# Layer with recurrent, sparse-attention, delta-rule, cross-attention and feed-forward parts

A Trainium2 kernel in raw Bass, and a series of changes to it. Each change is traced through the code, then its result is given.

The kernel keeps activations feature-major, as 128-partition chunks of 256 tokens, in two large SBUF buffers, `z` and `W`, whose chunks are reused under many names. Weights stream through four ring slots, ordered by `w_landed` and `w_used`, and matmul results go to the PSUM banks `G` and `M`. Every engine runs its own program with its own `Fori` loops, and counting semaphores alone order the engines against each other. Attention handles two heads per turn: GpSimd stages operands, TensorE multiplies, VectorE and ScalarE do the softmax, and ScalarE copies each head out and raises `a_ev`. A loop of four turns then runs the delta-rule heads in pairs, interleaved on TensorE with gated branch projections, and `d["y"]` counts its finished turns.

## The inputs

The reference program's inputs, by name, type and shape:

~~~text
x: float32 [1, 256, 2048]
mem: float32 [1, 256, 2048]
ln_mix: float32 [1, 2048]
w_in: float32 [1, 2048, 13144]
conv_a_w: float32 [1, 4, 1024]
conv_a_b: float32 [1, 1024]
lru_wa: float32 [1, 8, 128, 128]
lru_ba: float32 [1, 1024]
lru_wx: float32 [1, 8, 128, 128]
lru_bx: float32 [1, 1024]
lru_lambda: float32 [1, 1024]
dsa_q_norm: float32 [1, 512]
dsa_w_uq: float32 [1, 512, 8, 128]
dsa_w_uqi: float32 [1, 512, 8, 64]
dsa_kv_norm: float32 [1, 256]
dsa_w_uk: float32 [1, 256, 8, 128]
dsa_w_uv: float32 [1, 256, 8, 128]
gdn_conv_w: float32 [1, 4, 3072]
gdn_a_log: float32 [1, 8]
gdn_dt_bias: float32 [1, 8]
gdn_o_norm: float32 [1, 128]
p_a: float32 [1, 1024, 2048]
p_b: float32 [1, 1024, 2048]
p_c: float32 [1, 1024, 2048]
w_o: float32 [1, 2048, 2048]
ln_mem: float32 [1, 2048]
mem_norm: float32 [1, 2048]
x_wq: float32 [1, 2048, 512]
x_wkv: float32 [1, 2048, 1024]
x_wo: float32 [1, 512, 2048]
ln_ffn: float32 [1, 2048]
ffn_w_up: float32 [1, 2048, 11264]
ffn_conv_w: float32 [1, 3, 11264]
ffn_w_down: float32 [1, 5632, 2048]
ln_f: float32 [2048]
~~~

## The kernel

This version passes the check below. Parts that the changes do not touch are left out, as marked.

~~~python
from contextlib import ExitStack
import numpy as np
import concourse.bass as bass
from concourse import mybir
F32 = mybir.dt.float32
ALU = mybir.AluOpType
ACT = mybir.ActivationFunctionType
AX = mybir.AxisListType
P = 128
T = 256
NT = T // P
D = 2048
KC = D // P
N_MEM = 256
EPS = 1e-6
LRU_CH = 8
LRU_C = 8.0
QR, KVR = 4, 2
HEADS = 8
IDX_DIM = 64
TOPK = min(256, T // 4)
XHEADS = 4
FF_CH = 44
DOWN_BLOCKS = 22
LEVELS = 7
WSLOTS = 4
NEG = -1.0e30
TAKEN = -float(2.0 ** 127)
Z_GZ, Z_AGATE, Z_AX, Z_CQ, Z_CKV, Z_KIDX, Z_SMALL, Z_Q, Z_K, Z_V = 0, 8, 16, 24, 28, 30, 31, 32, 40, 48
Z_CH = 56
Z_FLAT = 32
C_ID, C_ONE, C_TRI, C_MASK = 0, 128, 256, 384
C_NEG = C_MASK + LEVELS * P
C_EPS = C_NEG + NT * T
C_N = C_EPS + 8
PARAMS = [("ln_mix", 16), ("mem_norm", 16), ("ln_mem", 16), ("ln_ffn", 16), ("ln_f", 16),
# ... lines 37 to 43 left out
P_N = _at
R_MEM = 0
R_IN = R_MEM + 8 // WSLOTS
R_DSA = R_IN + Z_CH // WSLOTS
R_AB = R_DSA + 8 // WSLOTS
R_C = R_AB + 48 // WSLOTS
R_WO = R_C + 24 // WSLOTS
R_X = R_WO + KC // WSLOTS
R_UP = R_X + 8 // WSLOTS
R_DOWN = R_UP + 2 * FF_CH // WSLOTS
def build(nc, dr, out):
    ctx = ExitStack()
    with ctx:
        def sb(name, shape):
            return ctx.enter_context(nc.sbuf_tensor(name, shape, F32))
        def sem(name):
            return ctx.enter_context(nc.semaphore(name))
# ... lines 61 to 63 left out
        hT = sb("hT", [P, KC, T])
        mem_k = sb("mem_k", [P, XHEADS, N_MEM])
        mem_v = sb("mem_v", [P, NT, XHEADS * P])
        z = sb("z", [P, Z_CH, T])
        W = sb("W", [P, 56, T])
        wring = [sb(f"wring{s}", [P, DOWN_BLOCKS * P]) for s in range(WSLOTS)]
        tiny = sb("tiny", [P, 640])
        G = [ctx.enter_context(nc.psum_tensor(f"G{i}", [P, 512], F32)) for i in range(2)]
        M = [ctx.enter_context(nc.psum_tensor(f"M{i}", [P, 512], F32)) for i in range(6)]
        ident = consts[:, C_ID:C_ID + P]
        ones = consts[:, C_ONE:C_ONE + P]
        tri = consts[:, C_TRI:C_TRI + P]
        negmask = consts[:, C_NEG:C_NEG + NT * T].rearrange("p (m t) -> p m t", m=NT)
        eps = consts[:, C_EPS:C_EPS + 1]
        def level_mask(l):
            return consts[:, C_MASK + l * P:C_MASK + (l + 1) * P]
        def col(name, c):
            return prm[:, bass.ds(PCOL[name] + c, 1)]
        def flat(ap):
            return ap.rearrange("p c t -> p (c t)")
        def wide(lo, hi):
            return flat(W[:, lo:hi, :])
        sq = W[:, 0:KC, :]
        rt = wide(16, 17)
        mem_in, mem_h = z[:, 0:KC, :], z[:, KC:2 * KC, :]
        ctmp = [wide(40, 41), wide(41, 42)]
        xc, lr, li, la, lt = (W[:, 8 * i:8 * i + 8, :] for i in range(5))
        dsq, drt = W[:, 42:48, :], wide(48, 50)
        qF, kF, qiF = W[:, 0:8, :], W[:, 8:16, :], W[:, 24:28, :]
        vT = wide(16, 24).rearrange("p (m n) -> p m n", m=NT)
        score = W[:, 28:30, :]
        rl = [wide(30, 31), wide(31, 32)]
        sbias = W[:, 32:34, :]
        att_s = [W[:, 34:36, :], W[:, 36:38, :]]
        att_pT = [W[:, 38:40, :], W[:, 40:42, :]]
        att_q = [wide(42, 43), wide(43, 44)]
        att_v = [wide(44, 45).rearrange("p (m n) -> p m n", m=NT), wide(45, 46).rearrange("p (m n) -> p m n", m=NT)]
        yB = W[:, 48:56, :]
        xqF = W[:, 0:4, :]
        yX = W[:, 48:52, :]
        yA = z[:, Z_AGATE:Z_AGATE + 8, :]
        yC = z[:, Z_GZ:Z_GZ + 8, :]
        merged = z[:, 16:32, :]
        ff = z[:, 0:FF_CH, :]
        def quad(ap):
            return ap.rearrange("p (q n) -> p q n", q=4)
        g_sq, g_rt = wide(0, 4), wide(4, 8)
        g_ug, g_db = wide(0, 2), wide(2, 4)
        g_bd, g_at = wide(0, 2), wide(2, 4)
        g_dec, g_qk = wide(4, 6), wide(6, 8)
        g_q2, g_k2, g_v2 = wide(8, 10), wide(10, 12), wide(12, 14)
        g_eg, g_vt = wide(14, 16), wide(16, 18)
        g_kt, g_ktail = wide(18, 19), wide(19, 20)
        g_kw, g_qd = wide(20, 22), wide(22, 24)
        EBUF = 4
        g_e = [wide(24 + 2 * i, 26 + 2 * i) for i in range(EBUF)]
        sg, gt = wide(32, 34), wide(34, 36)
        g_t, g_tt, g_ms, g_tb = wide(38, 40), wide(40, 42), wide(42, 44), wide(44, 46)
        g_v0, g_s, g_r, g_v1 = wide(46, 47), wide(47, 48), wide(36, 37), wide(37, 38)
        g_osq, g_ort = wide(24, 26), wide(26, 28)
        _t = [0]
        def small(n):
            _t[0] += n
            return tiny[:, _t[0] - n:_t[0]]
        tokc = small(64).rearrange("p (m n) -> p m n", m=NT)
        widx = small(16).rearrange("p (m n) -> p m n", m=NT)
        beta = small(16)
        gdec = small(16)
        gcum = small(16)
        sp_x, sp_e, sp_s, sp_z, sp_p = (small(24) for _ in range(5))
        sp = small(24)
        ea = small(8)
        lam_n, lam_p = small(8), small(8)
        top8 = small(16).rearrange("p (m n) -> p m n", m=NT)
        amax = [small(2), small(2)]
        asum = [small(2), small(2)]
        w_landed = [sem(f"w_landed{s}") for s in range(WSLOTS)]
        w_used = [sem(f"w_used{s}") for s in range(WSLOTS)]
        const_in, x_in, mem_loaded = sem("const_in"), sem("x_in"), sem("mem_loaded")
        n_sq, n_ss, n_rt, n_h = sem("n_sq"), sem("n_ss"), sem("n_rt"), sem("n_h")
# ... lines 144 to 154 left out
        idx_mm, idx_relu, idx_acc, sel_done = sem("idx_mm"), sem("idx_relu"), sem("idx_acc"), sem("sel_done")
        a_stage, a_mm, a_max, a_exp, a_p, a_tr, a_pt, a_o, a_ev = (sem(n) for n in
            ("a_stage", "a_mm", "a_max", "a_exp", "a_p", "a_tr", "a_pt", "a_o", "a_ev"))
        d = {n: sem("d_" + n) for n in (
            "sq", "ss", "rt", "v2", "rank1", "qk", "bc", "vtr", "prod", "diff", "dec", "vt", "at", "kt",
# ... lines 160 to 168 left out
        def dyn(ap, i, n=1):
            return ap[:, bass.ds(i, n), :].rearrange("p c t -> p (c t)")
        @block.sync
        def _(sp_eng):
            def load(s, r, src, cols):
                sp_eng.wait_ge(w_used[s], r)
                sp_eng.dma_start(wring[s][:, 0:cols], src).then_inc(w_landed[s], 16)
            def job(name, i):
                return dr[name][bass.ds(i, 1)].rearrange("a p c -> p (a c)")
# ... lines 178 to 225 left out
        def _(pe):
            def landed(s, r):
                pe.wait_ge(w_landed[s], (r + 1) * 16)
            def norm_sums(n):
                pe.wait_ge(n_sq, 4 * n + 4)
                for c in range(KC):
                    q = pe.matmul(M[0][:, 0:T], ones, sq[:, c, :], start=c == 0, stop=c == KC - 1)
                q.then_inc(n_ss, 1)
            def chunk(dst, s, first, count, rhs, step=P):
                for k in range(count):
                    q = pe.matmul(dst, wring[s][:, (first + k) * P:(first + k + 1) * P], rhs(k),
                                  start=k == 0, stop=k == count - 1)
                return q
# ... lines 239 to 267 left out
            for c in range(QR):
                pe.matmul(M[0][:, 0:T], ones, dsq[:, c, :], start=c == 0, stop=c == QR - 1)
            for c in range(KVR):
                q = pe.matmul(M[0][:, T:2 * T], ones, dsq[:, QR + c, :], start=c == 0, stop=c == KVR - 1)
            q.then_inc(lat_ss, 1)
            pe.wait_ge(memv_ev, 2)
# ... lines 274 to 277 left out
            for m in range(NT):
                q = pe.matmul(M[2][:, m * 8:(m + 1) * 8], tri, gdec[:, m * 8:(m + 1) * 8], start=True, stop=True)
            q.then_inc(gcum_mm, 1)
            pe.wait_ge(xconv, LRU_CH)
            for j in range(2 * LRU_CH):
# ... lines 283 to 286 left out
                if j >= 3:
                    pe.wait_ge(lru_sig, j - 2)
                q = pe.matmul(bank[:, 0:T], wring[s][:, c * P:(c + 1) * P], xc[:, c, :], start=True, stop=True)
                q.then_inc(lru_mm, 1)
                if c == LRU_CH - 1:
# ... lines 292 to 296 left out
            def proj_bank():
                if e >= 4:
                    pe.wait_ge(prj_ev, e - 3)
                return M[e % 4]
# ... lines 301 to 325 left out
            for m in range(NT):
                for h in range(HEADS):
                    e = m * HEADS + h
                    if e >= 4:
                        pe.wait_ge(idx_relu, e - 3)
                    o = IDX_DIM * (h % 2)
                    pe.matmul(M[e % 4][:, 0:T], qiF[o:o + IDX_DIM, h // 2, m * P:(m + 1) * P],
                              z[o:o + IDX_DIM, Z_KIDX, :], start=True, stop=True).then_inc(idx_mm, 1)
            def attention(first, pairs, keys):
                with pe.Fori(0, pairs) as i:
                    n = i * 2 + first
                    for u in range(2):
                        pe.wait_ge(a_stage, n + (u + 1))
                        pe.wait_ge(a_max, n + u + 1)
                        for m in range(NT):
                            q = pe.matmul(M[u][:, m * T:(m + 1) * T], att_q[u][:, m * P:(m + 1) * P],
                                          dyn(keys, i * 2 + u), start=True, stop=True)
                        q.then_inc(a_mm, 1)
                    for u in range(2):
                        pe.wait_ge(a_p, n + (u + 1))
                        for m in range(NT):
                            for k in range(NT):
                                q = pe.transpose(M[2 + u][:, k * T + m * P:k * T + (m + 1) * P],
                                                 att_s[u][:, m, k * P:(k + 1) * P], ident)
                        q.then_inc(a_tr, 1)
                    for u in range(2):
                        pe.wait_ge(a_pt, n + (u + 1))
                        for k in range(NT):
                            q = pe.matmul(M[4 + u][:, 0:T], att_v[u][:, k, :], att_pT[u][:, k, :],
                                          start=k == 0, stop=k == NT - 1)
                        q.then_inc(a_o, 1)
            pe.wait_ge(idx_relu, 2 * HEADS)
            attention(0, HEADS // 2, kF)
            y_of = {0: yA, 1: yB, 2: yC}
            def branch(n, slot0, base, r0, y, lo, hi):
                for b in range(lo, hi):
                    i = min(b // 16, 2)
                    s, r = (slot0 + i) % WSLOTS, r0 + (slot0 + i) // WSLOTS
                    if b == 0:
                        pe.wait_ge(b_exp, n + base + 1)
                    if b == 32:
                        pe.wait_ge(b_sum, n + base + 1)
                    if b in (0, 16, 32):
                        landed(s, r)
                    if b < 32:
                        k = b % 16
                        q = pe.matmul(G[0][:, i * T:(i + 1) * T], wring[s][:, k * P:(k + 1) * P], hT[:, k, :],
                                      start=k == 0, stop=k == 15)
                    else:
                        c, k = (b - 32) // 8, b % 8
                        q = pe.matmul(G[1][:, c * T:(c + 1) * T], wring[s][:, (c * 8 + k) * P:(c * 8 + k + 1) * P],
                                      y[:, k, :], start=k == 0, stop=k == 7)
                    if b in (15, 31, 47):
                        q.then_inc(w_used[s], 1)
                    if b == 31:
                        pe.drain().then_inc(b_gate, 1)
                    if b == 47:
                        pe.drain().then_inc(b_proj, 1)
            pe.wait_ge(a_ev, HEADS)
            pe.wait_ge(lru_done, 1)
            with pe.Fori(0, HEADS // 2) as it:
                def unit(j, lo, hi):
                    branch(it * 4, 3 * j, j, R_AB + it * 3, y_of[j // 2], lo, hi)
                pe.wait_ge(d["sq"], it + 1)
                for i in range(2):
                    q = pe.matmul(M[3 * i][:], ones, g_sq[:, i * 512:(i + 1) * 512], start=True, stop=True)
                q.then_inc(d["ss"], 1)
                pe.wait_ge(d["v2"], it + 1)
                for p in range(4):
                    q = pe.transpose(M[2][:, p * P:(p + 1) * P], g_v2[:, p * P:(p + 1) * P], ident)
                q.then_inc(d["vtr"], 1)
                unit(0, 0, 10)
                pe.wait_ge(d["rank1"], it + 1)
                pe.matmul(M[3][:], ones, g_ug, start=True, stop=True)
                pe.matmul(M[4][:], ones, g_db, start=True, stop=True).then_inc(d["bc"], 1)
                unit(0, 10, 18)
                pe.wait_ge(d["qk"], it + 1)
                for u in range(2):
                    pe.transpose(M[5][:, u * P:(u + 1) * P], g_k2[:, 2 * u * P:(2 * u + 1) * P], ident)
                for p in range(4):
                    ks = g_k2[:, p * P:(p + 1) * P]
                    pe.matmul(M[0][:, p * P:(p + 1) * P], ks, ks, start=True, stop=True)
                    q = pe.matmul(M[1][:, p * P:(p + 1) * P], ks, g_q2[:, p * P:(p + 1) * P], start=True, stop=True)
                q.then_inc(d["prod"], 1)
                unit(0, 18, 38)
                pe.wait_ge(d["e"], it * LEVELS + 1)
# ... lines 412 to 418 left out
                for l in range(1, LEVELS):
# ... lines 420 to 422 left out
                    for p in range(4):
                        q = pe.matmul(M[3][:, p * P:(p + 1) * P], e[:, p * P:(p + 1) * P], g_t[:, p * P:(p + 1) * P],
                                      start=True, stop=True)
                    q.then_inc(d["m1"], 1)
                    unit(*fill[2 * l - 1])
                    pe.wait_ge(d["ms"], it * (LEVELS - 1) + l)
                    for p in range(4):
                        c = slice(p * P, (p + 1) * P)
                        if l < LEVELS - 1:
                            pe.matmul(M[4][:, c], g_tt[:, c], g_ms[:, c], start=True, stop=True)
                        q = pe.matmul(M[5][:, c], g_ms[:, c], g_tt[:, c], start=True, stop=True)
                    q.then_inc(d["x"], 1)
                    unit(*fill[2 * l])
                pe.wait_ge(d["tb"], it + 1)
                for u in range(2):
                    p = 2 * u
                    q = pe.matmul(M[0][:, u * P:(u + 1) * P], g_tb[:, p * P:(p + 1) * P], g_vt[:, p * P:(p + 1) * P],
                                  start=True, stop=True)
                q.then_inc(d["v0mm"], 1)
                unit(3, 16, 24)
                pe.wait_ge(d["v0"], it + 1)
                pe.wait_ge(d["kt"], it + 1)
                for u in range(2):
                    q = pe.matmul(M[2][:, u * P:(u + 1) * P], g_ktail[:, u * P:(u + 1) * P], g_v0[:, u * P:(u + 1) * P],
                                  start=True, stop=True)
                q.then_inc(d["smm"], 1)
                for u in range(2):
                    p = 2 * u
                    pe.matmul(M[1][:, p * P:(p + 1) * P], g_v0[:, u * P:(u + 1) * P], g_qk[:, p * P:(p + 1) * P],
                              start=True, stop=True)
                unit(3, 24, 32)
                pe.wait_ge(d["s"], it + 1)
                for u in range(2):
                    p = 2 * u + 1
                    q = pe.matmul(M[3][:, u * P:(u + 1) * P], g_kw[:, p * P:(p + 1) * P], g_s[:, u * P:(u + 1) * P],
                                  start=True, stop=True)
                q.then_inc(d["ksmm"], 1)
                unit(3, 32, 40)
                pe.wait_ge(d["r"], it + 1)
                for u in range(2):
                    p = 2 * u + 1
                    q = pe.matmul(M[4][:, u * P:(u + 1) * P], g_tb[:, p * P:(p + 1) * P], g_r[:, u * P:(u + 1) * P],
                                  start=True, stop=True)
                q.then_inc(d["v1mm"], 1)
                pe.wait_ge(d["v1"], it + 1)
                for u in range(2):
                    p = 2 * u + 1
                    pe.matmul(M[1][:, p * P:(p + 1) * P], g_s[:, u * P:(u + 1) * P], g_qd[:, p * P:(p + 1) * P],
                              start=True, stop=False)
                    q = pe.matmul(M[1][:, p * P:(p + 1) * P], g_v1[:, u * P:(u + 1) * P], g_qk[:, p * P:(p + 1) * P],
                                  start=False, stop=True)
                q.then_inc(d["o"], 1)
                unit(3, 40, 48)
                pe.wait_ge(d["osq"], it + 1)
                pe.matmul(M[2][:], ones, g_osq, start=True, stop=True).then_inc(d["oss"], 1)
            pe.wait_ge(d["y"], HEADS // 2)
            with pe.Fori(0, 2) as it:
                for j in range(4):
                    branch(it * 4, 3 * j, 16 + j, R_C + it * 3, yC, 0, 48)
            pe.wait_ge(b_sum, 1 + 24)
            with pe.Fori(0, KC // WSLOTS) as r:
                for s in range(WSLOTS):
                    landed(s, R_WO + r)
                    pe.wait_ge(o_ev, r * WSLOTS + s + 1)
                    chunk(G[s % 2][:, 0:T], s, 0, KC, lambda k: merged[:, k, :]).then_inc(o_mm, 1)
                    pe.drain().then_inc(w_used[s], 1)
            norm_sums(2)
            pe.wait_ge(n_h, 3 * KC)
            for s in range(WSLOTS):
                landed(s, R_X)
                if s >= 2:
                    pe.wait_ge(xq_ev, s - 1)
                chunk(G[s % 2][:, 0:T], s, 0, KC, lambda k: hT[:, k, :]).then_inc(xq_mm, 1)
                pe.drain().then_inc(w_used[s], 1)
            pe.wait_ge(xq_ev, 4)
            attention(HEADS, XHEADS // 2, mem_k)
            pe.wait_ge(a_ev, HEADS + XHEADS)
            for s in range(WSLOTS):
                landed(s, R_X + 1)
                for c in range(4):
                    n = 4 * s + c
                    if n >= 2:
                        pe.wait_ge(xo_ev, n - 1)
                    chunk(G[n % 2][:, 0:T], s, 4 * c, 4, lambda k: yX[:, k, :]).then_inc(xo_mm, 1)
                pe.drain().then_inc(w_used[s], 1)
            norm_sums(3)
            pe.wait_ge(n_h, 4 * KC)
            with pe.Fori(0, 2 * FF_CH // WSLOTS) as r:
                for s in range(WSLOTS):
                    landed(s, R_UP + r)
                    pe.wait_ge(up_conv, r * WSLOTS + s + 1)
                    chunk(G[s % 2][:, 0:T], s, 0, KC, lambda k: hT[:, k, :]).then_inc(up_mm, 1)
                    pe.drain().then_inc(w_used[s], 1)
            pe.wait_ge(up_h, FF_CH)
            with pe.Fori(0, 2 * KC // WSLOTS) as r:
                for s in range(WSLOTS):
                    landed(s, R_DOWN + r)
# ... lines 520 to 530 left out
        def _(act):
            def hold(s, value):
                act.wait_ge(s, value)
                act.sem_inc(act_turns, 1)
            def norm(n, src):
                for q in range(4):
                    act.activation(flat(sq[:, 4 * q:4 * q + 4, :]), flat(src[:, 4 * q:4 * q + 4, :]),
                                   ACT.Square).then_inc(n_sq, 1)
                act.wait_ge(n_ss, n + 1)
                act.activation(rt, M[0][:, 0:T], ACT.Sqrt, bias=eps, scale=1.0 / D).then_inc(n_rt, 1)
            act.dma_start(mem_in, dr["mem"]).then_inc(mem_loaded, 16)
            act.dma_start(consts[:], dr["consts"]).then_inc(const_in, 16)
            act.dma_start(prm[:], dr["prm"]).then_inc(const_in, 16)
            act.dma_start(xT[:], dr["x"]).then_inc(x_in, 16)
            act.wait_ge(const_in, 32)
            act.wait_ge(mem_loaded, 16)
            norm(0, mem_in)
            act.wait_ge(x_in, 16)
            act.wait_ge(n_h, KC)
            norm(1, xT)
            for s in range(WSLOTS):
                act.wait_ge(memk_mm, s + 1)
                act.copy(mem_k[:, s, :], G[s % 2][:, 0:T]).then_inc(memk_ev, 1)
            act.wait_ge(memv_mm, 1)
            for m in range(NT):
                act.copy(mem_v[:, m, :], M[1 + m][:]).then_inc(memv_ev, 1)
            act.sem_inc(in_ev, 2)
            with act.Fori(0, Z_FLAT // WSLOTS) as r:
                for s in range(WSLOTS):
                    hold(in_mm, r * WSLOTS + s + 1)
                    act.copy(dyn(z, r * WSLOTS + s), G[s % 2][:, 0:T]).then_inc(in_ev, 1)
            with act.Fori(0, (Z_CH - Z_FLAT) // WSLOTS) as r:
                for s in range(WSLOTS):
                    c = r * WSLOTS + s
                    hold(in_mm, c + (Z_FLAT + 1))
                    act.copy(dyn(z, c + Z_FLAT), G[s % 2][:, 0:T]).then_inc(in_ev, 1)
                    hold(qconv, c + 1)
                    act.activation(dyn(z, c + Z_FLAT), ctmp[s % 2], ACT.Silu).then_inc(qsilu, 1)
            act.activation(flat(z[:, Z_GZ:Z_GZ + 8, :]), flat(z[:, Z_GZ:Z_GZ + 8, :]), ACT.Silu).then_inc(gates_act, 1)
            act.activation(flat(yA), flat(yA), ACT.Gelu_apprx_tanh).then_inc(gates_act, 1)
            act.activation(flat(dsq), flat(z[:, Z_CQ:Z_CQ + 6, :]), ACT.Square).then_inc(lat_sq, 1)
            act.wait_ge(lat_ss, 1)
            act.activation(drt[:, 0:T], M[0][:, 0:T], ACT.Sqrt, bias=eps, scale=1.0 / (QR * P)).then_inc(lat_rt, 1)
            act.activation(drt[:, T:2 * T], M[0][:, T:2 * T], ACT.Sqrt, bias=eps, scale=1.0 / (KVR * P)).then_inc(lat_rt, 1)
            act.wait_ge(sp_in, 1)
            act.activation(sp_e, sp_x, ACT.Abs)
            act.activation(ea, prm[:, PCOL["gdn_a_log"]:PCOL["gdn_a_log"] + 8], ACT.Exp)
# ... lines 578 to 596 left out
            for e, dst in enumerate(dsts):
                act.wait_ge(prj_mm, e + 1)
                act.copy(dst, M[e % 4][:]).then_inc(prj_ev, 1)
            for e in range(NT * HEADS):
                act.wait_ge(idx_mm, e + 1)
                if e >= 2:
                    act.wait_ge(idx_acc, e - 1)
                act.activation(rl[e % 2], M[e % 4][:, 0:T], ACT.Relu).then_inc(idx_relu, 1)
            def attention(first, pairs, dst):
                with act.Fori(0, pairs) as i:
                    n = i * 2 + first
                    for u in range(2):
                        act.wait_ge(a_max, n + (u + 3))
                        for m in range(NT):
                            q = act.activation(att_s[u][:, m, :], att_s[u][:, m, :], ACT.Exp, bias=amax[u][:, m:m + 1],
                                               accum_out=asum[u][:, m:m + 1])
                        q.then_inc(a_exp, 1)
                    for u in range(2):
                        act.wait_ge(a_tr, n + (u + 1))
                        act.copy(flat(att_pT[u]), M[2 + u][:]).then_inc(a_pt, 1)
                    for u in range(2):
                        hold(a_o, n + (u + 1))
                        act.copy(dyn(dst, i * 2 + u), M[4 + u][:, 0:T]).then_inc(a_ev, 1)
            attention(0, HEADS // 2, yB)
            def gate(n):
                act.wait_ge(b_gate, n + 1)
                act.wait_ge(b_sum, n + 1)
                act.activation(sg, G[0][:], ACT.Exp, scale=-1.0).then_inc(b_exp, 1)
            act.sem_inc(b_exp, 1)
            with act.Fori(0, HEADS // 2) as it:
                act.activation(g_sq[:, 0:512], dyn(z, it * 2 + Z_Q, 2), ACT.Square)
                act.activation(g_sq[:, 512:1024], dyn(z, it * 2 + Z_K, 2), ACT.Square).then_inc(d["sq"], 1)
                act.wait_ge(d["ss"], it + 1)
                for i in range(2):
# ... lines 631 to 657 left out
                act.wait_ge(d["o"], it + 1)
                act.activation(g_osq, M[1][:], ACT.Square).then_inc(d["osq"], 1)
                act.wait_ge(d["oss"], it + 1)
                act.activation(g_ort, M[2][:], ACT.Sqrt, bias=eps, scale=1.0 / P).then_inc(d["ort"], 1)
            with act.Fori(0, 8) as i:
                gate(i + 16)
            act.wait_ge(o_ev, 2 + KC)
            norm(2, xT)
            for s in range(WSLOTS):
                act.wait_ge(xq_mm, s + 1)
                act.copy(xqF[:, s, :], G[s % 2][:, 0:T]).then_inc(xq_ev, 1)
            attention(HEADS, XHEADS // 2, yX)
            act.wait_ge(xo_ev, KC)
            norm(3, xT)
            with act.Fori(0, FF_CH // 2) as i:
                for u in range(2):
                    act.wait_ge(up_conv, i * 4 + (2 * u + 4))
                    act.activation(wide(4 + u, 5 + u), wide(2 * u, 2 * u + 1), ACT.Silu).then_inc(up_silu, 1)
            act.wait_ge(dn_ev, 2 + KC)
            norm(4, xT)
        @block.vector
        def _(dve):
            def norm(n, src, gain):
                dve.wait_ge(n_rt, n + 1)
                dve.reciprocal(rt, rt)
                dve.drain()
                dst = mem_h if n == 0 else hT
                for c in range(KC):
                    dve.scalar_tensor_tensor(out=dst[:, c, :], in0=src[:, c, :], scalar=col(gain, c), in1=rt,
                                             op0=ALU.mult, op1=ALU.mult).then_inc(n_h, 1)
            def conv(dst, src, name, taps, chunks, c, bias=None):
                def w(k):
                    return prm[:, bass.ds(PCOL[name] + k * chunks + c, 1)]
                if bias is None:
                    dve.tensor_scalar(dst, src, w(taps - 1), None, ALU.mult)
                else:
                    dve.tensor_scalar(dst, src, w(taps - 1), bias, ALU.mult, ALU.add)
                for lag in range(1, taps):
                    dve.drain()
                    q = dve.scalar_tensor_tensor(out=dst[:, lag:T], in0=src[:, 0:T - lag], scalar=w(taps - 1 - lag),
                                                 in1=dst[:, lag:T], op0=ALU.mult, op1=ALU.add)
                return q
            dve.sem_inc(b_sum, 1)
            dve.sem_inc(a_max, 2)
            dve.sem_inc(o_ev, 2)
            dve.sem_inc(dn_ev, 2)
            dve.sem_inc(up_conv, 2)
            dve.wait_ge(const_in, 32)
            norm(0, mem_in, "mem_norm")
            norm(1, xT, "ln_mix")
            with dve.Fori(0, LRU_CH) as c:
                dve.wait_ge(in_ev, c + (Z_AX + 3))
                conv(dyn(xc, c), dyn(z, c + Z_AX), "conv_a_w", 4, LRU_CH, c, bias=col("conv_a_b", c)).then_inc(xconv, 1)
            with dve.Fori(0, (Z_CH - Z_FLAT) // 2) as i:
                for u in range(2):
                    c = i * 2 + u
                    dve.wait_ge(in_ev, c + (Z_FLAT + 3))
                    conv(ctmp[u], dyn(z, c + Z_FLAT), "gdn_conv_w", 4, Z_CH - Z_FLAT, c).then_inc(qconv, 1)
            dve.wait_ge(lat_rt, 2)
            dve.reciprocal(drt, drt)
            dve.drain()
            for c in range(QR + KVR):
                name, cc, r = ("dsa_q_norm", c, drt[:, 0:T]) if c < QR else ("dsa_kv_norm", c - QR, drt[:, T:2 * T])
                q = dve.scalar_tensor_tensor(out=z[:, Z_CQ + c, :], in0=z[:, Z_CQ + c, :], scalar=col(name, cc), in1=r,
                                             op0=ALU.mult, op1=ALU.mult)
# ... lines 723 to 729 left out
            for m in range(NT):
                dve.tensor_tensor(sp_x[:, 8 + 8 * m:16 + 8 * m], tokc[:, m, 16:24], dtb, ALU.add)
            dve.tensor_scalar(widx, tokc[:, :, 0:8], float(HEADS ** -0.5 * IDX_DIM ** -0.5), None, ALU.mult)
            dve.drain().then_inc(sp_in, 1)
            dve.wait_ge(sp_ex, 1)
# ... lines 735 to 777 left out
            for m in range(NT):
                for h in range(HEADS):
                    e = m * HEADS + h
                    dve.drain()
                    dve.wait_ge(idx_relu, e + 1)
# ... lines 783 to 798 left out
            def attention(first, pairs, bias):
                scale = float(P ** -0.5)
                with dve.Fori(0, pairs) as i:
                    n = i * 2 + first
                    for u in range(2):
                        dve.wait_ge(a_mm, n + (u + 1))
                        if bias is None:
                            dve.tensor_scalar(flat(att_s[u]), M[u][:], scale, None, ALU.mult)
                        else:
                            dve.scalar_tensor_tensor(out=flat(att_s[u]), in0=M[u][:], scalar=scale, in1=flat(bias),
                                                     op0=ALU.mult, op1=ALU.add)
                        dve.drain()
                        dve.tensor_reduce(amax[u], att_s[u], AX.X, ALU.max)
                        dve.drain()
                        dve.tensor_scalar(amax[u], amax[u], -1.0, None, ALU.mult).then_inc(a_max, 1)
                    for u in range(2):
                        dve.wait_ge(a_exp, n + (u + 1))
                        dve.reciprocal(asum[u], asum[u])
                        dve.drain()
                        for m in range(NT):
                            q = dve.tensor_scalar(att_s[u][:, m, :], att_s[u][:, m, :], asum[u][:, m:m + 1], None, ALU.mult)
                        q.then_inc(a_p, 1)
            attention(0, HEADS // 2, sbias)
            def merge(n, c, first):
                dve.wait_ge(b_exp, n + 2)
                dve.tensor_scalar(sg, sg, 1.0, None, ALU.add)
                dve.drain()
                dve.reciprocal(sg, sg)
                dve.drain()
                dve.wait_ge(b_proj, n + 1)
                if first:
                    dve.tensor_tensor(dyn(merged, c, 2), G[1][:], sg, ALU.mult)
                else:
                    dve.tensor_tensor(gt, G[1][:], sg, ALU.mult)
                    dve.drain()
                    dve.tensor_tensor(dyn(merged, c, 2), dyn(merged, c, 2), gt, ALU.add)
                dve.drain().then_inc(b_sum, 1)
            def heads(ap):
                return ap.rearrange("p (q n) -> p q n", q=4)
            def over(ap):
                return ap.unsqueeze(1).broadcast_to([P, 4, P])
            with dve.Fori(0, HEADS // 2) as it:
# ... lines 841 to 860 left out
                q.then_inc(d["diff"], 1)
                dve.wait_ge(d["dec"], it + 1)
                dve.tensor_tensor(heads(g_dec), heads(g_dec), over(tri), ALU.mult)
                dve.drain()
                dve.wait_ge(d["prod"], it + 1)
                dve.tensor_tensor(g_bd, g_dec, M[4][:], ALU.mult)
                dve.drain()
                dve.tensor_tensor(g_at, g_bd, M[0][:], ALU.mult).then_inc(d["at"], 1)
                dve.tensor_tensor(g_qk, g_dec, M[1][:], ALU.mult)
                dve.tensor_tensor(g_kw, g_k2, g_eg, ALU.mult)
                dve.tensor_tensor(g_qd, g_q2, g_eg, ALU.mult)
                dve.wait_ge(d["vt"], it + 1)
                for u in range(2):
                    last = (2 * u + 1) * P - 1
                    q = dve.tensor_scalar(g_ktail[:, u * P:(u + 1) * P], g_kt[:, u * P:(u + 1) * P],
                                          g_dec[:, last:last + 1], None, ALU.mult)
                q.then_inc(d["kt"], 1)
                dve.wait_ge(d["etr"], it + 1)
                dve.tensor_tensor(heads(g_t), over(ident), heads(M[2][:]), ALU.subtract)
                dve.tensor_tensor(heads(g_tt), over(ident), heads(g_e[0]), ALU.subtract).then_inc(d["t"], 1)
                merge(it * 4, it * 4, True)
                for l in range(1, LEVELS):
                    dve.drain()
                    dve.wait_ge(d["x"], it * (LEVELS - 1) + l)
                    if l < LEVELS - 1:
                        dve.tensor_tensor(g_t, g_t, M[4][:], ALU.subtract)
                    dve.tensor_tensor(g_tt, g_tt, M[5][:], ALU.subtract).then_inc(d["t"], 1)
                    if l == 3:
                        merge(it * 4 + 1, it * 4 + 2, True)
                dve.wait_ge(d["v0mm"], it + 1)
                dve.tensor_copy(g_v0, M[0][:, 0:2 * P]).then_inc(d["v0"], 1)
                merge(it * 4 + 2, it * 4, False)
                dve.wait_ge(d["ksmm"], it + 1)
                for u in range(2):
                    q = dve.tensor_tensor(g_r[:, u * P:(u + 1) * P], g_vt[:, (2 * u + 1) * P:(2 * u + 2) * P],
                                          M[3][:, u * P:(u + 1) * P], ALU.subtract)
                q.then_inc(d["r"], 1)
                dve.wait_ge(d["v1mm"], it + 1)
                dve.tensor_copy(g_v1, M[4][:, 0:2 * P]).then_inc(d["v1"], 1)
                merge(it * 4 + 3, it * 4 + 2, False)
                dve.wait_ge(d["ort"], it + 1)
                dve.reciprocal(g_ort, g_ort)
                dve.drain()
                dve.scalar_tensor_tensor(out=g_ort, in0=M[1][:], scalar=col("gdn_o_norm", 0), in1=g_ort,
                                         op0=ALU.mult, op1=ALU.mult)
                dve.drain()
                dve.tensor_tensor(dyn(yC, it * 2, 2), dyn(yC, it * 2, 2), g_ort, ALU.mult).then_inc(d["y"], 1)
            with dve.Fori(0, 8) as i:
                merge(i + 16, i * 2, False)
            with dve.Fori(0, KC // 2) as i:
                for u in range(2):
# ... lines 912 to 914 left out
            norm(2, xT, "ln_mem")
            attention(HEADS, XHEADS // 2, None)
            for c in range(KC):
                dve.wait_ge(xo_mm, c + 1)
                dve.tensor_tensor(xT[:, c, :], xT[:, c, :], G[c % 2][:, 0:T], ALU.add).then_inc(xo_ev, 1)
            norm(3, xT, "ln_ffn")
            with dve.Fori(0, FF_CH // 2) as i:
                for u in range(2):
                    tg, tu = wide(2 * u, 2 * u + 1), wide(2 * u + 1, 2 * u + 2)
                    c = i * 2 + u
                    dve.wait_ge(up_mm, i * 4 + (2 * u + 1))
                    conv(tg, G[0][:, 0:T], "ffn_conv_w", 3, 2 * FF_CH, c).then_inc(up_conv, 1)
                    dve.wait_ge(up_mm, i * 4 + (2 * u + 2))
                    conv(tu, G[1][:, 0:T], "ffn_conv_w", 3, 2 * FF_CH, c + FF_CH).then_inc(up_conv, 1)
                    dve.drain()
                    dve.wait_ge(up_silu, c + 1)
                    dve.tensor_tensor(dyn(ff, c), wide(4 + u, 5 + u), tu, ALU.mult).then_inc(up_h, 1)
            with dve.Fori(0, KC // 2) as i:
                for u in range(2):
                    c = i * 2 + u
                    dve.wait_ge(dn_mm, c + 1)
                    dve.tensor_tensor(dyn(xT, c), dyn(xT, c), G[u][:, 0:T], ALU.add).then_inc(dn_ev, 1)
            norm(4, xT, "ln_f")
        @block.gpsimd
        def _(pool):
            def attention(first, pairs, queries, values):
                with pool.Fori(0, pairs) as i:
                    n = i * 2 + first
                    for u in range(2):
                        pool.wait_ge(a_ev, n + 0)
                        pool.tensor_copy(att_q[u], dyn(queries, i * 2 + u))
                        pool.tensor_copy(att_v[u], values[:, :, bass.ds((i * 2 + u) * P, P)])
                        pool.drain().then_inc(a_stage, 1)
            pool.wait_ge(prj_ev, 14)
            attention(0, HEADS // 2, qF, vT)
            pool.wait_ge(a_ev, HEADS)
            with pool.Fori(0, HEADS // 2) as it:
                pool.wait_ge(d["y"], it + 0)
                pool.tensor_copy(g_v2, dyn(z, it * 2 + Z_V, 2)).then_inc(d["v2"], 1)
                pool.wait_ge(d["at"], it + 1)
                for l in range(LEVELS):
                    if l >= EBUF:
                        if l == EBUF:
                            pool.wait_ge(d["t"], it * LEVELS + 1)
                        else:
                            pool.wait_ge(d["m1"], it * (LEVELS - 1) + l - EBUF)
                    pool.tensor_tensor(g_e[l % EBUF].rearrange("p (q n) -> p q n", q=4),
                                       g_at.rearrange("p (q n) -> p q n", q=4),
                                       level_mask(l).unsqueeze(1).broadcast_to([P, 4, P]), ALU.mult).then_inc(d["e"], 1)
            pool.wait_ge(xq_ev, 4)
            attention(HEADS, XHEADS // 2, xqF, mem_v)
def _chunks(w):
    k, m = w.shape
    return np.ascontiguousarray(w.reshape(k // P, P, m // P, P).transpose(2, 1, 0, 3).reshape(m // P, P, k))
def _group(jobs, n):
    j, p, c = jobs.shape
    return np.ascontiguousarray(jobs.reshape(j // n, n, p, c).transpose(0, 2, 1, 3).reshape(j // n, p, n * c))
def _cols(v):
    return np.asarray(v).reshape(-1, P).T
def _feature_major(x):
    t, dd = x.shape
    return np.ascontiguousarray(x.T.reshape(dd // P, P, t).transpose(1, 0, 2))
# ... lines 977 to 991 left out
def kernel(**inp):
# ... lines 993 to 1001 left out
    host = {
# ... lines 1003 to 1010 left out
        "w_uq": _group(_chunks(one["dsa_w_uq"].reshape(QR * P, -1)), 4),
        "w_uv": np.ascontiguousarray(one["dsa_w_uv"].reshape(KVR, P, HEADS * P)),
        "p_a": _group(_chunks(one["p_a"]), 2),
        "p_b": _group(_chunks(one["p_b"]), 2),
# ... lines 1015 to 1032 left out
    dr = {k: nc.dram_tensor("in_" + k, v.shape, F32, kind="ExternalInput").ap() for k, v in host.items()}
    out = nc.dram_tensor("out_0", (P, KC, T), F32, kind="ExternalOutput").ap()
# ... lines 1035 to 1039 left out
~~~

## The check

Each version is built for the chip and then run in the instruction-level simulator with its race detector on. The run must end, and the outputs must be finite and agree with the reference within bounds. A version can fail by a data race (a PSUM bank conflict among them), a semaphore race, a deadlock, NaN or inf, wrong values, a read of memory that it has not written, or a refusal by the build. The simulator fills memory that was never written with NaN and refuses most reads of bytes that still belong to an earlier tile.

## Change 1, to the kernel above

~~~diff
--- before.py
+++ after.py
@@ -381,7 +381,7 @@
                         pe.drain().then_inc(b_gate, 1)
                     if b == 47:
                         pe.drain().then_inc(b_proj, 1)
-            pe.wait_ge(a_ev, HEADS)
+            pe.wait_ge(a_ev, 1 + HEADS)
             pe.wait_ge(lru_done, 1)
             with pe.Fori(0, HEADS // 2) as it:
                 def unit(j, lo, hi):
@@ -475,7 +475,7 @@
                 unit(3, 40, 48)
                 pe.wait_ge(d["osq"], it + 1)
                 pe.matmul(M[2][:], ones, g_osq, start=True, stop=True).then_inc(d["oss"], 1)
-            pe.wait_ge(d["y"], HEADS // 2)
+            pe.wait_ge(d["y"], 1 + HEADS // 2)
             with pe.Fori(0, 2) as it:
                 for j in range(4):
                     branch(it * 4, 3 * j, 16 + j, R_C + it * 3, yC, 0, 48)
@@ -496,7 +496,7 @@
                 pe.drain().then_inc(w_used[s], 1)
             pe.wait_ge(xq_ev, 4)
             attention(HEADS, XHEADS // 2, mem_k)
-            pe.wait_ge(a_ev, HEADS + XHEADS)
+            pe.wait_ge(a_ev, 1 + HEADS + XHEADS)
             for s in range(WSLOTS):
                 landed(s, R_X + 1)
                 for c in range(4):
@@ -554,6 +554,7 @@
             act.wait_ge(memv_mm, 1)
             for m in range(NT):
                 act.copy(mem_v[:, m, :], M[1 + m][:]).then_inc(memv_ev, 1)
+            act.sem_inc(a_ev, 1)
             act.sem_inc(in_ev, 2)
             with act.Fori(0, Z_FLAT // WSLOTS) as r:
                 for s in range(WSLOTS):
@@ -699,6 +700,7 @@
                 return q
             dve.sem_inc(b_sum, 1)
             dve.sem_inc(a_max, 2)
+            dve.sem_inc(d["y"], 1)
             dve.sem_inc(o_ev, 2)
             dve.sem_inc(dn_ev, 2)
             dve.sem_inc(up_conv, 2)
@@ -941,7 +943,7 @@
                 with pool.Fori(0, pairs) as i:
                     n = i * 2 + first
                     for u in range(2):
-                        pool.wait_ge(a_ev, n + 0)
+                        pool.wait_ge(a_ev, n + 1)
                         pool.tensor_copy(att_q[u], dyn(queries, i * 2 + u))
                         pool.tensor_copy(att_v[u], values[:, :, bass.ds((i * 2 + u) * P, P)])
                         pool.drain().then_inc(a_stage, 1)
~~~

The change starts `a_ev` and `d["y"]` at one by `sem_inc` and raises most of their waits by one, leaving two waits on GpSimd as they were. Two things are to be checked: whether `wait_ge(a_ev, HEADS)` keeps the first `g_v2` copy behind attention's reads of `kF`, and whether `wait_ge(d["y"], it + 0)` keeps later `g_v2` copies behind the earlier pair's transposes.

`a_ev` holds 1 before any head, so `pool.wait_ge(a_ev, HEADS)` opens at 8 after seven copies, heads 0 to 6. The `g_v2` copy behind it writes chunks 12 and 13 of `W`, which are `kF` for heads 4 and 5. Head 6's copy stands behind `hold(a_o, n + (u + 1))` at 7, which TensorE raises after the score matmuls of those heads. The Trainium skill's TensorE page says that matmuls complete in program order, so these reads have ended.

With `d["y"]` starting at 1, turn `it` asks for only `it - 1` finished turns. Between two `g_v2` copies, however, GpSimd passes `pool.wait_ge(d["at"], it + 1)`. VectorE raises `d["at"]` after `dve.wait_ge(d["prod"], it + 1)`, and TensorE raises `d["prod"]` after that turn's four transposes of `g_v2`. The next copy follows them.

The raised waits, 9 and 13 and `n + 1` on `a_ev` and 5 on `d["y"]`, still stand for 8, 12, `n` and 4 real events.

Verdict: it passes the check.

Result: the version passed the check.

## Change 2, on top of change 1

~~~diff
--- before.py
+++ after.py
@@ -949,9 +949,9 @@
                         pool.drain().then_inc(a_stage, 1)
             pool.wait_ge(prj_ev, 14)
             attention(0, HEADS // 2, qF, vT)
-            pool.wait_ge(a_ev, HEADS)
+            pool.wait_ge(a_ev, 1 + HEADS)
             with pool.Fori(0, HEADS // 2) as it:
-                pool.wait_ge(d["y"], it + 0)
+                pool.wait_ge(d["y"], it + 1)
                 pool.tensor_copy(g_v2, dyn(z, it * 2 + Z_V, 2)).then_inc(d["v2"], 1)
                 pool.wait_ge(d["at"], it + 1)
                 for l in range(LEVELS):
~~~

The change raises by one the wait on `a_ev` before GpSimd's pair loop and the wait on `d["y"]` inside it. Two things are to be checked: whether `a_ev` reaches `1 + HEADS` without anything that GpSimd does after that wait, and whether `d["y"]` can reach `it + 1` on every turn, the first included, before that turn's `g_v2` copy.

`a_ev` is raised on ScalarE once before the loops and once per head, so 1 + 8 gives the 9 asked for after the eighth copy. Each copy rests on `a_o`, and through it on `a_stage`, which GpSimd raises eight times inside `attention(0, HEADS // 2, qF, vT)`, ahead of the raised wait. Inside that call the waits ask for 1, 3, 5 and 7, the start plus 0, 2, 4 and 6 copies, so each pair needs earlier pairs only. The count of 9 needs nothing from GpSimd's later program.

`d["y"]` is 1 from the `sem_inc` that VectorE executes before `dve.wait_ge(const_in, 32)`, and turn 0 asks for 1. Turn `it` asks for the start plus `it` multiplies into `yC`. The multiply ending the previous turn takes from GpSimd that turn's `d["v2"]` and its `d["e"]` increments, all issued before the new wait. `pe.wait_ge(d["v2"], it + 1)` likewise asks for the current turn's copy only. The counts 1, 2, 3 and 4 are reached in turn, and no circle closes.

Verdict: it passes the check.

Result: the version passed the check.

## Change 3, to the kernel above

~~~diff
--- before.py
+++ after.py
@@ -120,7 +120,7 @@
         sg, gt = wide(32, 34), wide(34, 36)
         g_t, g_tt, g_ms, g_tb = wide(38, 40), wide(40, 42), wide(42, 44), wide(44, 46)
         g_v0, g_s, g_r, g_v1 = wide(46, 47), wide(47, 48), wide(36, 37), wide(37, 38)
-        g_osq, g_ort = wide(24, 26), wide(26, 28)
+        g_osq, g_ort = wide(0, 2), wide(2, 4)
         _t = [0]
         def small(n):
             _t[0] += n
~~~

The change moves `g_osq` and `g_ort` from chunks 24 to 27 of `W` to chunks 0 to 3. Two things are to be checked: whether every read of `g_bd` and `g_at` has ended before ScalarE writes `g_osq` and `g_ort`, and whether VectorE's last use of `g_ort` has ended before ScalarE writes the next turn's `g_sq`.

`g_osq` now lies on chunks 0 and 1 with `g_bd`, and `g_ort` on chunks 2 and 3 with `g_at`. VectorE reads `g_bd` to make `g_at`; GpSimd reads `g_at` for its products, which TensorE's level matmuls take as `e`. ScalarE writes `g_osq` after `act.wait_ge(d["o"], it + 1)`, and TensorE raises `d["o"]` after the levels and after VectorE's `d["v1"]`. The data flow puts these reads first.

ScalarE ends a turn with the Sqrt into `g_ort`, and the next turn opens with two Squares and no wait. The first covers chunks 0 and 1, where `d["oss"]` had closed `g_osq`. The second, into `g_sq[:, 512:1024]`, covers chunks 2 and 3, the Sqrt's bytes, with no wait between the two writes. This pair on ScalarE is met first.

The Sqrt's signal, `d["ort"]`, only releases VectorE, whose reciprocal and multiplies then use `g_ort`. ScalarE does not wait for `d["y"]`, so on a chip too the Square can overwrite factors still in use.

Verdict: it fails with a data race.

Result: the version failed with a data race.

~~~text
RaceCondition: Single-core race (core 0)
WRITE(W) without proper synchronization with prior op WRITE(W) which is Activation instruction #229, but this WRITE is only synchronized with Activation instructions through #228.
Prior Instruction I-2675 : ACT Activation wait:S[d_oss]>=R[Activation_tmp_2576] out=[dt.float32@W_set+512:[[14336, 128], [1, 512]]] in=[dt.float32@M2_set:[[512, 128], [1, 512]], dt.float32@consts_set+1792:[[1800, 128], [1, 1]], 0.0078125, 0] func=ActivationFunctionType.Sqrt  update:S[d_ort]++1
Current Instruction I-2575 : ACT Activation out=[dt.float32@W_set+512:[[14336, 128], [1, 512]]] in=[dt.float32@z_set:R[Activation_tmp_2573][[14336, 128], [1, 512]], 0, 1, 0] func=ActivationFunctionType.Square  update:S[d_sq]++1
~~~

## Change 4, on top of change 2

~~~diff
--- before.py
+++ after.py
@@ -381,7 +381,7 @@
                         pe.drain().then_inc(b_gate, 1)
                     if b == 47:
                         pe.drain().then_inc(b_proj, 1)
-            pe.wait_ge(a_ev, 1 + HEADS)
+            pe.wait_ge(a_ev, HEADS)
             pe.wait_ge(lru_done, 1)
             with pe.Fori(0, HEADS // 2) as it:
                 def unit(j, lo, hi):
~~~

The change lowers TensorE's wait on `a_ev` before the pair loop from `1 + HEADS` to `HEADS`, with the starting `sem_inc` of `a_ev` kept. Two things are to be checked: whether TensorE writes `M[5]` in the pair loop only after ScalarE's copy of the eighth head has read it, and whether all of `yB` is written before `branch` reads it.

The lowered wait asks for 8, the start of 1 plus seven copies, so head 7's copy out of `M[5]` is not counted. The loop then opens with `pe.wait_ge(d["sq"], it + 1)`, ahead of every matmul in it. ScalarE raises `d["sq"]` by its second Square, issued after `attention(0, HEADS // 2, yB)`, whose last instruction is head 7's copy. The Trainium skill's PSUM page calls ScalarE's queue strict FIFO, so the copy has run when `d["sq"]` reaches 1. The first write of `M[5]` stands further on, behind `d["qk"]`.

`y_of[j // 2]` gives `yA` for units 0 and 1, so `yB` is read by units 2 and 3 only, from `b` 32. Its first seven chunks are counted by `a_ev`; the eighth is written by the same copy, before `d["sq"]`. In turn 0, unit 2 also waits at `b == 0` for `b_exp` at 3, the opening increment plus two gate activations, which ScalarE runs after that copy. All of `yB` is written before it is read.

Verdict: it passes the check.

Result: the version passed the check.
